# A change to a kernel

A Trainium2 kernel in Tile. Each change is traced through the code before it is run; then its result is given, and at the end why.

## The inputs

From the reference program:

~~~python
D_MODEL = 1024
BATCH = 1
SEQ = 1024
DEPTH = 1
N_MEM = 256
D_MIX = D_MODEL
ML_HEADS = 4
ML_DH = D_MIX // 2 // ML_HEADS
ML_W = ML_HEADS * ML_DH
ML_CHUNK = 64
CONV_W = 4
FX_HEADS = 8
FX_DH = (D_MIX - ML_W) // FX_HEADS
FX_W = FX_HEADS * FX_DH
Q_BLOCK = 128
X_HEADS = 4
X_DH = D_MODEL // X_HEADS
D_FF = 4 * D_MODEL
EPS = 1e-6
IN_SIZES = (2 * ML_W, ML_W, ML_W, ML_HEADS, ML_HEADS, FX_W, FX_W, FX_W, FX_HEADS)
IN_COLS = 4 * ML_W + 2 * ML_HEADS + 3 * FX_W + FX_HEADS
kernel_name = "hymba_mlstm_fox_hybrid"
_drawn_inputs = setup_inputs
def setup_inputs(seed: int = 0) -> dict:
    key = jax.random.key(seed)
    ks = jax.random.split(key, 24)
    f32 = jnp.float32
    def w(k, shape, fan_in):
        return jax.random.normal(k, shape, f32) * (fan_in ** -0.5)
    def gain(k, shape):
        return 1.0 + 0.1 * jax.random.normal(k, shape, f32)
    def small(k, shape):
        return 0.01 * jax.random.normal(k, shape, f32)
    return {
        "x": jax.random.normal(ks[0], (BATCH, SEQ, D_MODEL), f32),
        "mem": jax.random.normal(ks[1], (BATCH, N_MEM, D_MODEL), f32),
        "ln1": gain(ks[2], (DEPTH, D_MODEL)),
        "w_in": w(ks[3], (DEPTH, D_MODEL, IN_COLS), D_MODEL),
        "ml_conv_w": w(ks[4], (DEPTH, CONV_W, 2 * ML_W), CONV_W),
        "ml_conv_b": small(ks[5], (DEPTH, 2 * ML_W)),
        "ml_b_i": small(ks[6], (DEPTH, ML_HEADS)),
        "ml_b_f": 3.0 + 0.1 * jax.random.normal(ks[7], (DEPTH, ML_HEADS), f32),
        "ml_norm": gain(ks[8], (DEPTH, ML_W)),
        "fx_b_f": 3.0 + 0.1 * jax.random.normal(ks[9], (DEPTH, FX_HEADS), f32),
        "w_out": w(ks[10], (DEPTH, D_MIX, D_MODEL), D_MIX),
        "ln_x": gain(ks[11], (DEPTH, D_MODEL)),
        "ln_mem": gain(ks[12], (DEPTH, D_MODEL)),
        "w_xq": w(ks[13], (DEPTH, D_MODEL, D_MODEL), D_MODEL),
        "w_xkv": w(ks[14], (DEPTH, D_MODEL, 2 * D_MODEL), D_MODEL),
        "w_xo": w(ks[15], (DEPTH, D_MODEL, D_MODEL), D_MODEL),
        "ln2": gain(ks[16], (DEPTH, D_MODEL)),
        "w_ff1": w(ks[17], (DEPTH, D_MODEL, D_FF), D_MODEL),
        "w_ff2": w(ks[18], (DEPTH, D_FF, D_MODEL), D_FF),
        "ln_f": gain(ks[19], (D_MODEL,)),
    }
def setup_inputs(seed=0):
    import zlib
    import numpy as np
    out = dict(_drawn_inputs(seed))
    spreads = {}
    factors = {'ml_conv_b': 8.0,
     'ml_b_i': 64.0,
     'ml_b_f': 30.192,
     'fx_b_f': 31.696,
     'ln_x': 5.23,
     'ln_mem': 3.704}
    for name, (base, spread) in spreads.items():
        noise = np.random.default_rng([zlib.crc32(name.encode()), seed]).standard_normal(out[name].shape)
        drawn = base * np.exp(spread * noise) if base else spread * noise
        out[name] = __import__('jax').numpy.asarray(drawn.astype(out[name].dtype))
    for name, factor in factors.items():
        out[name] = (out[name] * factor).astype(out[name].dtype)
    return out
~~~

## The kernel

This version passes the check below. Lines that stand in the diff are not repeated here, as marked.

~~~python
from contextlib import ExitStack
import numpy as np
import concourse.bass as bass
import concourse.tile as tile
from concourse import mybir
from concourse._compat import with_exitstack
F32 = mybir.dt.float32
F32R = mybir.dt.float32r
AF = mybir.ActivationFunctionType
ALU = mybir.AluOpType
PSUM = bass.MemoryType.PSUM
DRAM = bass.MemoryType.DRAM
P = 128
T = 1024
TH = 512
D = 1024
KT = D // P
NM = 256
MLH = 4
FXH = 8
FXD = 64
XH = 4
DFF = 4096
EPS = 1e-6
BIG = 1e30
def log1p_poly(degree=11):
    n = 400
    t = np.cos(np.pi * (np.arange(n) + 0.5) / n)
    x = (t + 1) / 2
    c = np.polynomial.chebyshev.Chebyshev.fit(x, np.log1p(x) / x, degree - 1, domain=[0, 1])
    return [float(v) for v in c.convert(kind=np.polynomial.Polynomial).coef[::-1]]
@with_exitstack
def hybrid_layer(ctx: ExitStack, tc: tile.TileContext, a: dict, out: bass.AP):
    nc = tc.nc
    v, s, g = nc.vector, nc.scalar, nc.gpsimd
    pool = ctx.enter_context(tc.tile_pool(name="sb", bufs=1))
    psum = ctx.enter_context(tc.tile_pool(name="ps", bufs=1, space=PSUM))
    dram = ctx.enter_context(tc.tile_pool(name="dr", bufs=1, space=DRAM))
    count = [0]
    def name(tag):
        count[0] += 1
        return f"{tag}_{count[0]}"
    def sb(tag, shape, bufs, dt=F32):
# ... lines 44 to 61 stand in the diff
    ones = const("ones", [P, P])
# ... lines 63 to 70 stand in the diff
            s.activation(hi, src, AF.Copy)
            v.tensor_tensor(out=lo, in0=src, in1=hi.bitcast(F32), op=ALU.subtract)
        else:
# ... lines 74 to 83 stand in the diff
        nc.tensor.matmul(ps, w[1], x[0], start=first, stop=False)
        nc.tensor.matmul(ps, w[0], x[1], start=False, stop=False)
        nc.tensor.matmul(ps, w[0], x[0], start=False, stop=last)
# ... lines 87 to 99 stand in the diff
        v.tensor_tensor(out=out_, in0=y, in1=t, op=ALU.mult)
    def spread(ps, cols, n):
        for t in range(n):
            nc.tensor.matmul(ps[:, t * P : (t + 1) * P], cols[:, t : t + 1].broadcast_to([P, P]), ident, start=True, stop=True)
    def sum_cols(ps, src, n):
# ... lines 105 to 120 stand in the diff
        return rb
# ... lines 122 to 128 stand in the diff
        wv = both(w, lambda t: t.rearrange("p (k c) -> p k c", k=kn))
        for half, n in order or [(hf, n) for n in range(tiles) for hf in range(2)]:
            ps = mm()
            for k in range(kn):
                mm3(ps, both(wv, lambda t: t[:, k, n * P : (n + 1) * P]), both(x[half], lambda t: t[:, k]), k == 0, k == kn - 1)
            yield n, half, ps
    VEC = {}
    at = 0
# ... lines 137 to 156 stand in the diff
        split(wg[:, :, dst : dst + n_], wg[:, :, dst + 32 : dst + 32 + n_], wg_raw[:, :, src])
    lf = w4((GW, T))
    ii = w4((GW, T))
    for hf in range(2):
        ps = mm()
        for k in range(KT):
            for p_ in (1, 0):
# ... lines 164 to 170 stand in the diff
    s.activation(e, lf, AF.Abs)
    s.activation(e, e, AF.Exp, scale=-1.0)
    poly = log1p_poly()
    q = w4((GW, T))
    v.tensor_scalar(out=q, in0=e, scalar1=poly[0], scalar2=poly[1], op0=ALU.mult, op1=ALU.add)
    v.tensor_tensor(out=q, in0=q, in1=e, op=ALU.mult)
    for c in poly[2:]:
        v.scalar_tensor_tensor(out=q, in0=q, scalar=c, in1=e, op0=ALU.add, op1=ALU.mult)
    v.scalar_tensor_tensor(out=lf, in0=lf, scalar=0.0, in1=q, op0=ALU.min, op1=ALU.subtract)
    on = w4((GW, T))
    g.memset(on, 1.0)
    cum = e
    v.tensor_tensor_scan(out=cum, data0=on, data1=lf, initial=0.0, op0=ALU.mult, op1=ALU.add)
    rel = q
    v.tensor_tensor(out=rel, in0=ii, in1=cum, op=ALU.subtract)
    run = ii
    v.tensor_tensor_scan(out=run[0:MLH], data0=rel[0:MLH], data1=rel[0:MLH], initial=0.0, op0=ALU.max, op1=ALU.max)
    top = lf
    v.tensor_tensor(out=top[0:MLH], in0=cum[0:MLH], in1=run[0:MLH], op=ALU.add)
    neg = on
    v.tensor_scalar(out=neg[0:MLH], in0=run[0:MLH], scalar1=-1.0, scalar2=None, op0=ALU.mult)
    rows = dram.tile([16, T], F32, name="rows")
# ... lines 193 to 224 stand in the diff
            v.scalar_tensor_tensor(out=y, in0=z[:, j : j + T], scalar=vec[:, cw + j : cw + j + 1], in1=y, op0=ALU.mult, op1=ALU.add)
        t = z[:, 0:T]
        s.activation(t, y, AF.Tanh, scale=0.5)
        v.scalar_tensor_tensor(out=y, in0=t, scalar=1.0, in1=y, op0=ALU.add, op1=ALU.mult)
# ... lines 229 to 246 stand in the diff
                c0 = min(d0 * P, 256)
# ... lines 248 to 267 stand in the diff
            sum_cols(ps[:, 4:8], sq, 4)
            s.activation(dens[:, 4 * hf : 4 * hf + 4], ps[:, 0:4], AF.Abs)
# ... lines 270 to 276 stand in the diff
        rsqrt_cols(fac, sqs, 1.0 / P, 8)
        v.tensor_tensor(out=fac, in0=fac, in1=rd, op=ALU.mult)
        for hf in range(2):
            fb = sc()
            spread(fb, fac[:, 4 * hf : 4 * hf + 4], 4)
# ... lines 282 to 288 stand in the diff
    fqk = dram.tile([2, 2, 4, P, T], F32, name="fqk")
# ... lines 290 to 336 stand in the diff
                pw = wid // npc
                mx = []
                for b in range(npc):
                    sp = sc()
                    cols = slice(b * pw, b * pw + max(pw, 256))
# ... lines 342 to 502 stand in the diff
        norm_split(x2[hf], VEC["ln2"], hi, lo)
# ... lines 504 to 527 stand in the diff
        ff_down(b, us)
# ... lines 529 to 535 stand in the diff
    f = lambda n: np.asarray(i[n])
    fm = lambda x: np.ascontiguousarray(x.T.reshape(8, 128, -1).transpose(1, 0, 2))
    vc = lambda x: x.reshape(-1, 128).T
    w_in = f("w_in")[0]
    o = np.cumsum([0, 1024, 512, 512, 4, 4, 512, 512, 512, 8])
# ... lines 541 to 546 stand in the diff
        + [f("ml_conv_w")[0].reshape(4, 8, 128).transpose(2, 1, 0).reshape(128, 32)]
        + [vc(f("ml_conv_b")[0]), vc(f("ml_norm")[0]), pad(f("ml_b_i")[0]), pad(np.concatenate([f("ml_b_f")[0], f("fx_b_f")[0]]))],
        axis=1,
    )
    xkv = f("w_xkv")[0]
    return {
        "x": fm(f("x")[0]),
        "mem": fm(f("mem")[0]),
# ... lines 555 to 563 stand in the diff
        "w_xo": stat(f("w_xo")[0]),
        "w_ff1": stat(f("w_ff1")[0]),
        "w_ff2": np.stack([stat(f("w_ff2")[0][512 * b : 512 * b + 512], 256) for b in range(8)]),
    }
def kernel(**inputs):
    import concourse.bacc as _bacc
    from concourse.bass_utils import run_bass_kernel_spmd as _run
    arrays = _layout(inputs)
# ... lines 572 to 578 stand in the diff
    return np.ascontiguousarray(y.transpose(2, 1, 0)).reshape(1, T, D)
~~~

## The check

Each version is built for the chip and then run in the instruction-level simulator with its race detector on. The run must end, and the outputs must be finite and agree with the reference within bounds. A version can fail by a data race, a semaphore race, a deadlock, NaN or inf, wrong values, a read of memory that it has not written, or a refusal by the build. The simulator fills memory that was never written with NaN and refuses most reads of bytes that still belong to an earlier tile. Tile gives a tile its slot at its first write; tiles of one tag take their slots in the order in which the code first writes them, while other ready work may be reordered; a deadlock over slots is found when the kernel is built. The race detector takes semaphore waits and drains, with what follows from them, as order. Queue order serves between TensorE's matmuls and transposes, except in the row-tile case below; on another engine it does not order a compute instruction's write after an earlier compute instruction's read, whatever the distance. It also counts as data races, when nothing orders them, two engines on one PSUM bank and 32-partition quadrant, reads included; two matmuls from different row tiles of one tiling mode into one bank and quadrant; and two Pool instructions in which different Q7 cores both read or both write the same 16 partitions, the cores being counted from each operand's start partition. A wait on an engine's compute instruction covers its earlier compute instructions. Most reads of SBUF or PSUM bytes last written under another tensor's name are refused, padding included.

## Change 1, to the kernel above

~~~diff
--- before.py
+++ after.py
@@ -44,18 +44,24 @@
         return pool.tile(shape, dt, tag=tag, name=name(tag), bufs=bufs)
     def act(dt=F32R):
         return sb("act", [P, 8, TH], 6, dt)
+    BUFS = dict(a=2, b=2, c=2, d=2, e=2, f=2, g=1, p=2)
     def w4(shape=(P, 1024), dt=F32):
-        return sb("w4", list(shape), 9, dt)
-    def w2(shape=(P, 512), dt=F32):
-        return sb("w2", list(shape), 8, dt)
-    def col(n=1):
-        return sb("col", [P, 8], 16)[:, :n]
+        t = sb("w4", [P, 1024], 9, dt)[: shape[0]]
+        return t.rearrange("p (a b) -> p a b", b=shape[2]) if len(shape) == 3 else t
+    def z4():
+        return sb("z4", [P, T + 3], 2)
+    def w2(tag, n=512, dt=F32, p=P):
+        return sb("r_" + tag, [P, 512], BUFS[tag], dt)[:p, :n]
+    def col(tag, n=1, bufs=3):
+        return sb("c_" + tag, [P, 8], bufs)[:, :n]
     def sc():
-        return psum.tile([P, 512], F32, tag="sc", name=name("sc"), bufs=4)
+        return psum.tile([P, 512], F32, tag="sc", name=name("sc"), bufs=3)
     def tp():
         return psum.tile([P, 512], F32, tag="tp", name=name("tp"), bufs=2)
     def mm():
         return psum.tile([P, 512], F32, tag="mm", name=name("mm"), bufs=2)
+    def ov_():
+        return psum.tile([P, 512], F32, tag="ov", name=name("ov"), bufs=1)
     def const(n, shape, dt=F32):
         return pool.tile(shape, dt, tag=n, name=n, bufs=1)
     load = nc.sync.dma_start
@@ -63,8 +69,8 @@
     g.memset(ones, 1.0)
     ident = const("ident", [P, P])
     g.affine_select(out=ident, in_=ones, pattern=[[-1, P]], compare_op=ALU.is_equal, fill=0.0, base=0, channel_multiplier=1)
-    eps = const("eps", [P, 1])
-    g.memset(eps, EPS)
+    half = const("half", [P, 8])
+    g.memset(half, -0.5)
     vec = const("vec", [P, a["vec"].shape[1]])
     def split(hi, lo, src, scale=None):
         if scale is None:
@@ -74,10 +80,10 @@
             s.activation(hi, src, AF.Copy, scale=scale)
             v.scalar_tensor_tensor(out=lo, in0=src, scalar=scale, in1=hi.bitcast(F32), op0=ALU.mult, op1=ALU.subtract)
     def weights(src):
-        raw = sb("wr", [P, 1024], 3)
+        raw = sb("wr", [P, 1024], 2)
         load(raw, src)
-        hi = sb("wh", [P, 1024], 4, F32R)
-        lo = sb("wl", [P, 1024], 4, F32R)
+        hi = sb("wh", [P, 1024], 3, F32R)
+        lo = sb("wl", [P, 1024], 3, F32R)
         split(hi, lo, raw)
         return hi, lo
     def mm3(ps, w, x, first, last):
@@ -87,13 +93,11 @@
     def both(pair, f):
         return f(pair[0]), f(pair[1])
     def rsqrt_cols(out_, sums, scale, n):
-        var = col(n)
+        var = col("var", n)
         v.tensor_scalar(out=var, in0=sums, scalar1=scale, scalar2=EPS, op0=ALU.mult, op1=ALU.add)
-        root = col(n)
-        s.activation(root, var, AF.Sqrt)
-        y = col(n)
-        v.reciprocal(y, root)
-        t = col(n)
+        y = col("y", n)
+        g.tensor_tensor(out=y, in0=var, in1=half[:, :n], op=ALU.pow)
+        t = col("t", n)
         v.tensor_tensor(out=t, in0=y, in1=y, op=ALU.mult)
         v.tensor_tensor(out=t, in0=t, in1=var, op=ALU.mult)
         v.tensor_scalar(out=t, in0=t, scalar1=-0.5, scalar2=1.5, op0=ALU.mult, op1=ALU.add)
@@ -105,16 +109,16 @@
         for t in range(n):
             nc.tensor.matmul(ps[:, t : t + 1], src[:, t * P : (t + 1) * P], ones[:, 0:1], start=True, stop=True)
     def norm_spread(x, n=TH):
-        acc = w2((P, n))
+        acc = w2("b", n)
         for k in range(KT):
-            sq = acc if k == 0 else w2((P, n))
+            sq = acc if k == 0 else w2("c", n)
             s.activation(sq, x[:, k], AF.Square)
             if k:
                 v.tensor_tensor(out=acc, in0=sq, in1=acc, op=ALU.add)
         nt = n // P
         ps = tp()
         sum_cols(ps, acc, nt)
-        r = col(nt)
+        r = col("r", nt)
         rsqrt_cols(r, ps[:, :nt], 1.0 / D, nt)
         rb = tp()
         spread(rb, r, nt)
@@ -122,7 +126,7 @@
     def norm_split(x, gain, hi, lo, n=TH):
         rb = norm_spread(x, n)
         for k in range(KT):
-            h = w2((P, n))
+            h = w2("f", n)
             v.scalar_tensor_tensor(out=h, in0=x[:, k], scalar=vec[:, gain + k : gain + k + 1], in1=rb[:, :n], op0=ALU.mult, op1=ALU.mult)
             split(hi[:, k], lo[:, k], h)
     def proj(w, x, tiles, kn=KT, order=None):
@@ -137,20 +141,56 @@
     for n_, w_ in (("ln1", 8), ("ln_x", 8), ("ln_mem", 8), ("ln2", 8), ("ln_f", 8), ("conv_w", 32), ("conv_b", 8), ("ml_norm", 4), ("b_i", 1), ("b_f", 1)):
         VEC[n_] = at
         at += w_
+    load(vec, a["vec"])
+    kxd = dram.tile([XH, P, 2, 2, NM], F32, name="kxd")
+    vxd = dram.tile([XH, P, 2, 2, NM], F32, name="vxd")
+    def mem_norm():
+        xm = act(F32).rearrange("p a b -> p (a b)")[:, : KT * NM].rearrange("p (k c) -> p k c", k=KT)
+        load(xm, a["mem"])
+        hm = act().rearrange("p a b -> p (a b)").rearrange("p (e k c) -> p e k c", e=2, k=KT)
+        norm_split(xm, VEC["ln_mem"], hm[:, 0], hm[:, 1], NM)
+        return hm
+    def mem_keys(hm, n):
+        w = both(weights(a["w_xk"][n]), lambda t: t.rearrange("p (k c) -> p k c", k=KT))
+        ps = mm()
+        for k in range(KT):
+            mm3(ps[:, :NM], both(w, lambda t: t[:, k]), (hm[:, 0, k], hm[:, 1, k]), k == 0, k == KT - 1)
+        hi, lo = w2("p", NM, F32R), w2("p", NM, F32R)
+        split(hi, lo, ps[:, :NM])
+        load(kxd[n // 2, :, 0, n % 2], hi.bitcast(F32))
+        load(kxd[n // 2, :, 1, n % 2], lo.bitcast(F32))
+    def mem_values(hm, c):
+        pss = [mm(), mm()]
+        for i in range(4):
+            w = both(weights(a["w_xv"][c, i]), lambda t: t.rearrange("p (k c) -> p k c", k=2))
+            for t in range(2):
+                for k in range(2 * i, 2 * i + 2):
+                    x = (hm[:, 0, k, t * P : (t + 1) * P], hm[:, 1, k, t * P : (t + 1) * P])
+                    mm3(pss[t], x, both(w, lambda z: z[:, k % 2]), k == 0, k == KT - 1)
+        for t in range(2):
+            ps = pss[t]
+            hi, lo = w2("p", dt=F32R), w2("p", dt=F32R)
+            split(hi, lo, ps)
+            for e in range(2):
+                load(vxd[2 * c + e, :, 0, t], hi[:, e * NM : (e + 1) * NM].bitcast(F32))
+                load(vxd[2 * c + e, :, 1, t], lo[:, e * NM : (e + 1) * NM].bitcast(F32))
+    hm = mem_norm()
     xs = [act(F32), act(F32)]
     h = [(act(), act()), (act(), act())]
     for k in range(KT):
         load(xs[0][:, k], a["x"][:, k, 0:TH])
-        if k == 0:
-            load(vec, a["vec"])
     for k in range(0, KT, 4):
         load(xs[1][:, k : k + 4], a["x"][:, k : k + 4, TH:])
     for hf in range(2):
         norm_split(xs[hf], VEC["ln1"], *h[hf])
+    for n in range(8):
+        mem_keys(hm, n)
+    for n in range(2):
+        mem_values(hm, n)
     GW = 12
     wg_raw = const("wg_raw", [P, KT, 16])
     load(wg_raw, a["w_gate"])
-    wg = const("wg", [P, KT, P], F32R)
+    wg = w4((P, KT, P), F32R)
     g.memset(wg.bitcast(F32), 0.0)
     for src, dst in ((slice(0, 4), 0), (slice(4, 16), 64)):
         n_ = src.stop - src.start
@@ -164,7 +204,7 @@
                 nc.tensor.matmul(ps, wg[:, k], h[hf][p_][:, k], start=k == 0 and p_ == 1, stop=k == KT - 1 and p_ == 0)
         sl = slice(hf * TH, hf * TH + TH)
         for dst, q, b in ((ii, 0, "b_i"), (lf, 64, "b_f")):
-            t = w2((GW, TH))
+            t = w2("g", TH, p=GW)
             s.activation(t, ps[q + 32 : q + 32 + GW], AF.Copy)
             v.scalar_tensor_tensor(out=dst[:, sl], in0=ps[q : q + GW], scalar=vec[0:GW, VEC[b] : VEC[b] + 1], in1=t, op0=ALU.add, op1=ALU.add)
     e = w4((GW, T))
@@ -193,32 +233,34 @@
     load(rows[0:12, :], rel)
     load(rows[12:16, :], neg[0:MLH])
     gcol = const("gcol", [P, 8, GW])
+    ncol = const("ncol", [P, 8, FXH])
     emc = const("emc", [P, 8, MLH])
     tps = tp()
     for j in range(8):
         nc.tensor.transpose(tps[:, j * GW : (j + 1) * GW], rel[:, j * P : (j + 1) * P], ident[:GW, :GW])
     v.tensor_copy(gcol.rearrange("p a b -> p (a b)"), tps[:, : 8 * GW])
+    v.tensor_scalar(out=ncol, in0=gcol[:, :, MLH:], scalar1=-1.0, scalar2=None, op0=ALU.mult)
     tps = tp()
     for j in range(8):
         nc.tensor.transpose(tps[:, j * MLH : (j + 1) * MLH], top[0:MLH, j * P : (j + 1) * P], ident[:MLH, :MLH])
     s.activation(emc.rearrange("p a b -> p (a b)"), tps[:, : 8 * MLH], AF.Exp, scale=-1.0)
     def token_major(w_src, sink):
-        ws = [weights(w_src[c]) for c in range(4)]
-        ws = [both(w, lambda t: t.rearrange("p (k c) -> p k c", k=2)) for w in ws]
-        for t in range(8):
-            hf, tt = divmod(t, 4)
-            ps = mm()
-            for k in range(KT):
-                x = both(h[hf], lambda z: z[:, k, tt * P : (tt + 1) * P])
-                mm3(ps, x, both(ws[k // 2], lambda z: z[:, k % 2]), k == 0, k == KT - 1)
-            sink(t, ps)
+        for c in range(2):
+            ws = [both(weights(w_src[c, i]), lambda t: t.rearrange("p (k c) -> p k c", k=4)) for i in range(2)]
+            for t in range(8):
+                hf, tt = divmod(t, 4)
+                ps = mm()[:, 0:256]
+                for k in range(KT):
+                    x = both(h[hf], lambda z: z[:, k, tt * P : (tt + 1) * P])
+                    mm3(ps, x, both(ws[k // 4], lambda z: z[:, k % 4]), k == 0, k == KT - 1)
+                sink(t, c, ps)
     def conv_silu(n, hi, lo):
         w = weights(a["w_in"][n])
-        z = sb("z", [P, T + 3], 2)
+        z = z4()
         g.memset(z[:, 0:3], 0.0)
         for _, hf, ps in proj(w, h, 1):
             s.activation(z[:, 3 + hf * TH : 3 + hf * TH + TH], ps, AF.Copy)
-        y = w4()
+        y = z4()[:, :T]
         cw = VEC["conv_w"] + 4 * n
         v.tensor_scalar(out=y, in0=z[:, 0:T], scalar1=vec[:, cw : cw + 1], scalar2=vec[:, VEC["conv_b"] + n : VEC["conv_b"] + n + 1], op0=ALU.mult, op1=ALU.add)
         for j in range(1, 4):
@@ -229,18 +271,18 @@
         split(hi, lo, y, 0.5)
     mix = dram.tile([2, 2, P, KT, TH], F32, name="mix")
     mv = (act(), act())
-    def mv_sink(t, ps):
-        split(mv[0][:, t], mv[1][:, t], ps)
+    def mv_sink(t, c, ps):
+        split(mv[0][:, t, c * 256 : c * 256 + 256], mv[1][:, t, c * 256 : c * 256 + 256], ps)
     def ml_head(hd, q, k, og):
-        fac = col(8)
+        fac = col("fac", 8)
         nums = []
-        dens = col(8)
-        sqs = col(8)
+        dens = col("dens", 8)
+        sqs = col("sqs", 8)
         for hf in range(2):
-            nmb = w2()
+            nmb = w2("a")
             load(nmb, rows[12 + hd : 13 + hd, hf * TH : hf * TH + TH].broadcast_to([P, TH]))
-            num = tp()
-            acc = w2()
+            num = ov_()
+            acc = w2("b")
             last = 4 * hf + 3
             for j in range(last + 1):
                 d0 = max(0, j - 4 * hf)
@@ -248,20 +290,20 @@
                 sp = sc()
                 ks = both(k, lambda z: z[:, j * P : (j + 1) * P])
                 mm3(sp[:, c0:], ks, both(q, lambda z: z[:, hf * TH + c0 : hf * TH + TH]), True, True)
-                wt = acc if j == 0 else w2()
+                wt = acc if j == 0 else w2("c")
                 s.activation(wt[:, c0:], nmb[:, c0:], AF.Exp, bias=gcol[:, j, hd : hd + 1])
                 if j >= 4 * hf:
                     n_ = d0 * P + P - c0
                     g.affine_select(out=wt[:, c0 : c0 + n_], in_=wt[:, c0 : c0 + n_], pattern=[[1, n_]], compare_op=ALU.is_ge, fill=0.0, base=c0 - d0 * P, channel_multiplier=-1)
                 v.scalar_tensor_tensor(out=wt[:, c0:], in0=sp[:, c0:], scalar=float(P) ** -0.5, in1=wt[:, c0:], op0=ALU.mult, op1=ALU.mult)
-                wh, wl = w2(dt=F32R), w2(dt=F32R)
+                wh, wl = w2("d", dt=F32R), w2("e", dt=F32R)
                 split(wh[:, c0:], wl[:, c0:], wt[:, c0:])
                 if j:
                     g.tensor_tensor(out=acc[:, c0:], in0=wt[:, c0:], in1=acc[:, c0:], op=ALU.add)
                 mm3(num[:, c0:], both(mv, lambda z: z[:, j, hd * P : (hd + 1) * P]), (wh[:, c0:], wl[:, c0:]), j == 0, j == last)
-            nsb = w4()[:, :TH]
+            nsb = w2("f")
             s.activation(nsb, num, AF.Copy)
-            sq = w2()
+            sq = w2("g")
             s.activation(sq, num, AF.Square)
             ps = sc()
             sum_cols(ps[:, 0:4], acc, 4)
@@ -270,7 +312,7 @@
             v.tensor_copy(sqs[:, 4 * hf : 4 * hf + 4], ps[:, 4:8])
             nums.append(nsb)
         v.tensor_tensor(out=dens, in0=dens, in1=emc[:, :, hd], op=ALU.max)
-        rd = col(8)
+        rd = col("rd", 8)
         v.reciprocal(rd, dens)
         v.tensor_tensor(out=sqs, in0=sqs, in1=rd, op=ALU.mult)
         v.tensor_tensor(out=sqs, in0=sqs, in1=rd, op=ALU.mult)
@@ -282,7 +324,7 @@
             y = nums[hf]
             v.scalar_tensor_tensor(out=y, in0=y, scalar=vec[:, VEC["ml_norm"] + hd : VEC["ml_norm"] + hd + 1], in1=fb, op0=ALU.mult, op1=ALU.mult)
             v.scalar_tensor_tensor(out=y, in0=og[:, hf * TH : hf * TH + TH], scalar=1.0, in1=y, op0=ALU.add, op1=ALU.mult)
-            yh, yl = w2(dt=F32R), w2(dt=F32R)
+            yh, yl = w2("p", dt=F32R), w2("p", dt=F32R)
             split(yh, yl, y, 0.5)
             load(mix[hf, 0, :, hd], yh.bitcast(F32))
             load(mix[hf, 1, :, hd], yl.bitcast(F32))
@@ -290,47 +332,56 @@
     def fx_project(which, n):
         w = weights(a["w_in"][12 + 4 * which + n])
         for _, hf, ps in proj(w, h, 1):
-            hi, lo = w2(dt=F32R), w2(dt=F32R)
+            hi, lo = w2("p", dt=F32R), w2("p", dt=F32R)
             split(hi, lo, ps, FXD ** -0.5 if which == 0 else None)
             load(fqk[which, 0, n, :, hf * TH : hf * TH + TH], hi.bitcast(F32))
             load(fqk[which, 1, n, :, hf * TH : hf * TH + TH], lo.bitcast(F32))
-    for hd in range(MLH):
+    fvd = dram.tile([8, P, 2, 512], F32, name="fvd")
+    def fv_sink(t, c, ps):
+        o = w2("p", dt=F32R).rearrange("p (h c) -> p h c", h=4)
+        split(o[:, :, 0:FXD], o[:, :, FXD:], ps.rearrange("p (h c) -> p h c", h=4))
+        load(fvd[t, :, c], o.rearrange("p h c -> p (h c)").bitcast(F32))
+    def ml_project(hd):
         q = (w4(dt=F32R), w4(dt=F32R))
         k = (w4(dt=F32R), w4(dt=F32R))
         conv_silu(hd, *q)
         conv_silu(MLH + hd, *k)
-        if hd == 0:
-            token_major(a["w_mv"], mv_sink)
         og = w4()
         for _, hf, ps in proj(weights(a["w_in"][8 + hd]), h, 1):
             s.activation(og[:, hf * TH : hf * TH + TH], ps, AF.Tanh, scale=0.5)
-        ml_head(hd, q, k, og)
+        return q, k, og
+    token_major(a["w_mv"], mv_sink)
+    ready = ml_project(0)
+    for hd in range(MLH):
+        ml_head(hd, *ready)
+        if hd < MLH - 1:
+            ready = ml_project(hd + 1)
+        else:
+            token_major(a["w_fv"], fv_sink)
         fx_project(0, hd)
         fx_project(1, hd)
-    fv = [act(), act()]
-    def fv_sink(t, ps):
-        o = fv[t // 4].rearrange("p a b -> p (a b)").rearrange("p (j h c) -> p j h c", j=4, h=FXH)[:, t % 4]
-        pv = ps.rearrange("p (h c) -> p h c", h=FXH)
-        split(o[:, :, 0:FXD], o[:, :, FXD:], pv)
-    token_major(a["w_fv"], fv_sink)
-    fvv = [t.rearrange("p a b -> p (a b)").rearrange("p (j h c) -> p j h c", j=4, h=FXH) for t in fv]
+    fv = []
+    for t in range(8):
+        o = w4(dt=F32R)
+        load(o.bitcast(F32), fvd[t].rearrange("p a b -> p (a b)"))
+        fv.append(o.rearrange("p (h c) -> p h c", h=FXH))
     def fx_head(hd, om):
         n, e = divmod(hd, 2)
         rng = slice(e * FXD, e * FXD + FXD)
-        qs, kh, kl = w4(dt=F32R), w4(dt=F32R), w4(dt=F32R)
+        hs = act().rearrange("p a b -> p (a b)").rearrange("p (i c) -> p i c", i=4)
+        qs, kh, kl = hs[:, 0], hs[:, 1], hs[:, 2]
         for t, which, parts in ((qs, 0, (0, 1)), (kh, 1, (0, 0)), (kl, 1, (1, 1))):
             for r, part in enumerate(parts):
                 load(t[r * FXD : (r + 1) * FXD].bitcast(F32), fqk[which, part, n, rng, :])
-        ncb = w4()
+        ncb = hs[:, 3].bitcast(F32)
         load(ncb, rows[4 + hd : 5 + hd, :].broadcast_to([P, T]))
         for hf in range(2):
             pt = act(F32).rearrange("p a b -> p (a b)").rearrange("p (i c) -> p i c", i=4)
             for d in range(4):
                 i = 4 * hf + d
                 wid = (i + 1) * P
-                z = w4()
-                cc = col()
-                v.tensor_scalar(out=cc, in0=gcol[:, i, 4 + hd : 5 + hd], scalar1=-1.0, scalar2=None, op0=ALU.mult)
+                z = z4()[:, :T]
+                cc = ncol[:, i, hd : hd + 1]
                 g.tensor_scalar(out=z[:, :wid], in0=ncb[:, :wid], scalar1=1.0, scalar2=cc, op0=ALU.mult, op1=ALU.add)
                 g.affine_select(out=z[:, wid - P : wid], in_=z[:, wid - P : wid], pattern=[[-1, P]], compare_op=ALU.is_ge, fill=-BIG, base=0, channel_multiplier=1)
                 npc = 1 if wid <= 512 else 2
@@ -342,161 +393,144 @@
                     qt = qs[:, i * P : (i + 1) * P]
                     nc.tensor.matmul(sp[:, : max(pw, 256)], qt, kl[:, cols], start=True, stop=False)
                     nc.tensor.matmul(sp[:, : max(pw, 256)], qt, kh[:, cols], start=False, stop=True)
-                    m = col()
+                    m = col("mx", bufs=8)
                     v.tensor_tensor_reduce(out=pt[:, d, b * pw : (b + 1) * pw], in0=sp[:, :pw], in1=z[:, b * pw : (b + 1) * pw], scale=-1.0, scalar=3e38, op0=ALU.add, op1=ALU.min, accum_out=m)
                     mx.append(m)
                 m = mx[0]
                 if npc == 2:
                     v.tensor_tensor(out=m, in0=mx[0], in1=mx[1], op=ALU.min)
-                den = col()
+                den = col("den", bufs=4)
                 s.activation(pt[:, d, :wid], pt[:, d, :wid], AF.Exp, bias=m, scale=-1.0, accum_out=den)
-                rden = col()
+                rden = col("rden", bufs=4)
                 v.reciprocal(rden, den)
                 g.tensor_scalar(out=pt[:, d, :wid], in0=pt[:, d, :wid], scalar1=rden, scalar2=1.0, op0=ALU.mult, op1=ALU.mult)
             last = 4 * hf + 3
-            ov = mm()
+            ov = ov_()
             for j in range(last + 1):
                 d0 = max(0, j - 4 * hf)
                 c0 = min(d0 * P, 256)
                 ps = tp()
                 for d in range(d0, 4):
                     nc.tensor.transpose(ps[:, d * P : (d + 1) * P], pt[:, d, j * P : (j + 1) * P], ident)
-                ph, pl = w2(dt=F32R), w2(dt=F32R)
+                ph, pl = w2("d", dt=F32R), w2("e", dt=F32R)
                 if d0 == 3:
                     g.memset(ph[:, 256:384].bitcast(F32), 0.0)
                     g.memset(pl[:, 256:384].bitcast(F32), 0.0)
                 split(ph[:, d0 * P :], pl[:, d0 * P :], ps[:, d0 * P :])
-                vt = fvv[j // 4][:, j % 4, hd]
+                vt = fv[j][:, hd]
                 nc.tensor.matmul(ov[:, c0:], vt, pl[:, c0:], start=j == 0, stop=False)
                 nc.tensor.matmul(ov[:, c0:], vt, ph[:, c0:], start=False, stop=j == last)
-            t = w2()
+            t = w2("g")
             s.activation(t[0:FXD], ov[FXD:], AF.Copy)
-            v.tensor_tensor(out=om[rng, hf * TH : hf * TH + TH], in0=ov[0:FXD], in1=t[0:FXD], op=ALU.add)
-    kxd = dram.tile([4, P, 4, NM], F32, name="kxd")
-    vxd = dram.tile([4, P, 1024], F32, name="vxd")
-    def mem_norm():
-        xm = act(F32).rearrange("p a b -> p (a b)")[:, : KT * NM].rearrange("p (k c) -> p k c", k=KT)
-        load(xm, a["mem"])
-        hm = act().rearrange("p a b -> p (a b)").rearrange("p (e k c) -> p e k c", e=2, k=KT)
-        norm_split(xm, VEC["ln_mem"], hm[:, 0], hm[:, 1], NM)
-        return hm
-    def mem_keys(hm, n):
-        w = both(weights(a["w_xk"][n]), lambda t: t.rearrange("p (k c) -> p k c", k=KT))
-        ps = mm()
-        for k in range(KT):
-            mm3(ps[:, :NM], both(w, lambda t: t[:, k]), (hm[:, 0, k], hm[:, 1, k]), k == 0, k == KT - 1)
-        hi, lo = w2((P, NM), F32R), w2((P, NM), F32R)
-        split(hi, lo, ps[:, :NM])
-        load(kxd[n // 4, :, n % 4], hi.bitcast(F32))
-        load(kxd[2 + n // 4, :, n % 4], lo.bitcast(F32))
-    def mem_values(hm, c):
-        ws = [both(weights(a["w_xv"][c, i]), lambda t: t.rearrange("p (k c) -> p k c", k=2)) for i in range(4)]
-        for t in range(2):
-            ps = mm()
-            for k in range(KT):
-                x = (hm[:, 0, k, t * P : (t + 1) * P], hm[:, 1, k, t * P : (t + 1) * P])
-                mm3(ps, x, both(ws[k // 2], lambda z: z[:, k % 2]), k == 0, k == KT - 1)
-            hi, lo = w2(dt=F32R), w2(dt=F32R)
-            split(hi, lo, ps)
-            load(vxd[t, :, c * 512 : (c + 1) * 512], hi.bitcast(F32))
-            load(vxd[2 + t, :, c * 512 : (c + 1) * 512], lo.bitcast(F32))
+            v.tensor_tensor(out=om[hf][rng], in0=ov[0:FXD], in1=t[0:FXD], op=ALU.add)
+    x1d = dram.tile([2, P, KT, TH], F32, name="x1d")
+    def mix_load(k0):
+        out_ = []
+        for hf in range(2):
+            t = act().rearrange("p (e k) c -> p e k c", e=2)
+            for p_ in range(2):
+                load(t[:, p_].bitcast(F32), mix[hf, p_, :, k0 : k0 + 4])
+            out_.append((t[:, 0], t[:, 1]))
+        return out_
+    def out_proj(part, src, hf, sink):
+        for c in range(4):
+            w = both(weights(a["w_out"][part, c]), lambda t: t.rearrange("p (k c) -> p k c", k=4))
+            for e in range(2):
+                for hf_ in hf:
+                    ps = mm()
+                    for k in range(4):
+                        mm3(ps, both(w, lambda t: t[:, k, e * P : (e + 1) * P]), both(src[hf_], lambda t: t[:, k]), k == 0, k == 3)
+                    sink(2 * c + e, hf_, ps)
+    def half_sink(n, hf, ps):
+        t = w2("p")
+        load(t, a["x"][:, n, hf * TH : hf * TH + TH])
+        v.tensor_tensor(out=t, in0=ps, in1=t, op=ALU.add)
+        load(x1d[hf, :, n], t)
     for hd in range(FXH):
         if hd % 2 == 0:
-            om = w4()
+            om = [w2("f"), w2("f")]
         fx_head(hd, om)
-        if hd == 0:
-            hm = mem_norm()
         if hd % 2:
             for hf in range(2):
-                hi, lo = w2(dt=F32R), w2(dt=F32R)
-                split(hi, lo, om[:, hf * TH : hf * TH + TH])
+                hi, lo = w2("p", dt=F32R), w2("p", dt=F32R)
+                split(hi, lo, om[hf])
                 load(mix[hf, 0, :, MLH + hd // 2], hi.bitcast(F32))
                 load(mix[hf, 1, :, MLH + hd // 2], lo.bitcast(F32))
-        if hd < 6:
-            for n in range(8):
-                if n * 6 // 8 == hd:
-                    mem_keys(hm, n)
-        else:
-            mem_values(hm, hd - 6)
-    x1d = dram.tile([2, P, KT, TH], F32, name="x1d")
-    def residual_proj(w_src, src, base, keep):
-        outs = []
-        for hf in range(2):
-            y = act(F32)
-            for n in range(KT):
-                for _, _, ps in proj(weights(w_src[n]), src, 1, order=[(hf, 0)]):
-                    t = w2()
-                    load(t, base(hf, n))
-                    v.tensor_tensor(out=y[:, n], in0=ps, in1=t, op=ALU.add)
-                    if keep is not None:
-                        load(keep[hf, :, n], y[:, n])
-            outs.append(y)
-        return outs
-    mx_ = []
-    for hf in range(2):
-        hi, lo = act(), act()
-        for p_, t in enumerate((hi, lo)):
-            load(t.bitcast(F32), mix[hf, p_])
-        mx_.append((hi, lo))
-    x1 = residual_proj(a["w_out"], mx_, lambda hf, n: a["x"][:, n, hf * TH : hf * TH + TH], x1d)
+    out_proj(0, mix_load(0), (0, 1), half_sink)
+    mix_fx = mix_load(MLH)
+    x1 = []
+    for hf in range(2):
+        y = act(F32)
+        def full_sink(n, hf, ps):
+            t = w2("p")
+            load(t, x1d[hf, :, n])
+            v.tensor_tensor(out=y[:, n], in0=ps, in1=t, op=ALU.add)
+            load(x1d[hf, :, n], y[:, n])
+        out_proj(1, mix_fx, (hf,), full_sink)
+        x1.append(y)
     h2 = []
     for hf in range(2):
         hi, lo = act(), act()
         norm_split(x1[hf], VEC["ln_x"], hi, lo)
         h2.append((hi, lo))
-    kx, vx = [], []
-    for i in range(4):
-        t = w4((P, 4, NM), F32R)
-        load(t.bitcast(F32), kxd[i])
-        kx.append(t)
-    for i in range(4):
-        t = w4(dt=F32R)
-        load(t.bitcast(F32), vxd[i])
-        vx.append(t)
-    def cross_q(hf):
-        hi, lo = act(), act()
-        for n in range(KT):
-            for _, _, ps in proj(weights(a["w_xq"][n]), h2, 1, order=[(hf, 0)]):
-                split(hi[:, n], lo[:, n], ps, 1.0 / 16.0)
-        return hi, lo
-    def cross_attend(q, hf):
+    def cross_head(hd, hf, oh, ol):
+        kx, vx = w4(dt=F32R), w4(dt=F32R)
+        load(kx.bitcast(F32), kxd[hd].rearrange("p e k c -> p (e k c)"))
+        load(vx.bitcast(F32), vxd[hd].rearrange("p e m c -> p (e m c)"))
+        kx, vx = (t.rearrange("p (e k c) -> p e k c", e=2, k=2) for t in (kx, vx))
+        vx_parts = (vx[:, 0], vx[:, 1])
+        q = []
+        for kk in range(2):
+            t = w4(dt=F32R).rearrange("p (e c) -> p e c", e=2)
+            for _, _, ps in proj(weights(a["w_xq"][2 * hd + kk]), h2, 1, order=[(hf, 0)]):
+                split(t[:, 0], t[:, 1], ps, 1.0 / 16.0)
+            q.append((t[:, 0], t[:, 1]))
+        pts = [(w2("d", dt=F32R), w2("e", dt=F32R)) for _ in range(2)]
+        for ip in range(2):
+            pr = w2("a")
+            den, rden, mxc = col("den", 2, 4), col("rden", 2, 4), col("mx", 2, 8)
+            sp = sc()
+            for ii_ in range(2):
+                tok = slice((2 * ip + ii_) * P, (2 * ip + ii_ + 1) * P)
+                for kk in range(2):
+                    n = 2 * hd + kk
+                    mm3(sp[:, ii_ * NM : (ii_ + 1) * NM], both(q[kk], lambda z: z[:, tok]), (kx[:, 0, kk], kx[:, 1, kk]), kk == 0, kk == 1)
+            v.tensor_reduce(out=mxc, in_=sp.rearrange("p (h c) -> p h c", h=2), axis=mybir.AxisListType.X, op=ALU.max, negate=True)
+            for ii_ in range(2):
+                c = slice(ii_ * NM, (ii_ + 1) * NM)
+                s.activation(pr[:, c], sp[:, c], AF.Exp, bias=mxc[:, ii_ : ii_ + 1], accum_out=den[:, ii_ : ii_ + 1])
+            v.reciprocal(rden, den)
+            for ii_ in range(2):
+                c = slice(ii_ * NM, (ii_ + 1) * NM)
+                g.tensor_scalar(out=pr[:, c], in0=pr[:, c], scalar1=rden[:, ii_ : ii_ + 1], scalar2=1.0, op0=ALU.mult, op1=ALU.mult)
+            ps = tp()
+            for m in range(2):
+                for ii_ in range(2):
+                    nc.tensor.transpose(ps[:, (2 * m + ii_) * P : (2 * m + ii_ + 1) * P], pr[:, ii_ * NM + m * P : ii_ * NM + (m + 1) * P], ident)
+            for m in range(2):
+                th, tl = pts[m]
+                split(th[:, ip * 256 : ip * 256 + 256], tl[:, ip * 256 : ip * 256 + 256], ps[:, m * 256 : m * 256 + 256])
+        for kk in range(2):
+            n = 2 * hd + kk
+            ov = ov_()
+            for m in range(2):
+                mm3(ov, both(vx_parts, lambda z: z[:, m, kk * P : (kk + 1) * P]), pts[m], m == 0, m == 1)
+            split(oh[:, n], ol[:, n], ov)
+    os_ = []
+    for hf in range(2):
         oh, ol = act(), act()
         for hd in range(XH):
-            pts = [(w2(dt=F32R), w2(dt=F32R)) for _ in range(2)]
-            for ip in range(2):
-                pr = w2()
-                den, rden, mxc = col(2), col(2), col(2)
-                sp = sc()
-                for ii_ in range(2):
-                    tok = slice((2 * ip + ii_) * P, (2 * ip + ii_ + 1) * P)
-                    for kk in range(2):
-                        n = 2 * hd + kk
-                        mm3(sp[:, ii_ * NM : (ii_ + 1) * NM], both(q, lambda z: z[:, n, tok]), (kx[n // 4][:, n % 4], kx[2 + n // 4][:, n % 4]), kk == 0, kk == 1)
-                v.tensor_reduce(out=mxc, in_=sp.rearrange("p (h c) -> p h c", h=2), axis=mybir.AxisListType.X, op=ALU.max, negate=True)
-                for ii_ in range(2):
-                    c = slice(ii_ * NM, (ii_ + 1) * NM)
-                    s.activation(pr[:, c], sp[:, c], AF.Exp, bias=mxc[:, ii_ : ii_ + 1], accum_out=den[:, ii_ : ii_ + 1])
-                v.reciprocal(rden, den)
-                for ii_ in range(2):
-                    c = slice(ii_ * NM, (ii_ + 1) * NM)
-                    v.tensor_scalar(out=pr[:, c], in0=pr[:, c], scalar1=rden[:, ii_ : ii_ + 1], scalar2=None, op0=ALU.mult)
-                ps = tp()
-                for m in range(2):
-                    for ii_ in range(2):
-                        nc.tensor.transpose(ps[:, (2 * m + ii_) * P : (2 * m + ii_ + 1) * P], pr[:, ii_ * NM + m * P : ii_ * NM + (m + 1) * P], ident)
-                for m in range(2):
-                    th, tl = pts[m]
-                    split(th[:, ip * 256 : ip * 256 + 256], tl[:, ip * 256 : ip * 256 + 256], ps[:, m * 256 : m * 256 + 256])
-            for kk in range(2):
-                n = 2 * hd + kk
-                ov = mm()
-                for m in range(2):
-                    mm3(ov, (vx[m][:, n * P : (n + 1) * P], vx[2 + m][:, n * P : (n + 1) * P]), pts[m], m == 0, m == 1)
-                split(oh[:, n], ol[:, n], ov)
-        return oh, ol
-    qs_ = [cross_q(0), cross_q(1)]
-    os_ = [cross_attend(qs_[0], 0), cross_attend(qs_[1], 1)]
-    x2 = residual_proj(a["w_xo"], os_, lambda hf, n: x1d[hf, :, n], None)
+            cross_head(hd, hf, oh, ol)
+        os_.append((oh, ol))
+    x2 = []
+    for hf in range(2):
+        y = act(F32)
+        for n in range(KT):
+            for _, _, ps in proj(weights(a["w_xo"][n]), os_, 1, order=[(hf, 0)]):
+                t = w2("p")
+                load(t, x1d[hf, :, n])
+                v.tensor_tensor(out=y[:, n], in0=ps, in1=t, op=ALU.add)
+        x2.append(y)
     h3 = []
     for hf in range(2):
         hi, lo = act(), act()
@@ -504,24 +538,31 @@
         h3.append((hi, lo))
     NB = 8
     def ff_up(b):
-        us = []
-        for n in range(4):
-            uh, ul = w4(dt=F32R), w4(dt=F32R)
-            for _, hf, ps in proj(weights(a["w_ff1"][4 * b + n]), h3, 1):
+        us = [(w4(dt=F32R), w4(dt=F32R)) for _ in range(4)]
+        ws = {}
+        order = [(n, hf) for n in range(4) for hf in range(2)]
+        if b == 0:
+            order = [(n, hf) for hf in range(2) for n in range(3)] + order[6:]
+        for n, hf in order:
+            if n not in ws:
+                ws[n] = weights(a["w_ff1"][4 * b + n])
+            for _, _, ps in proj(ws[n], h3, 1, order=[(hf, 0)]):
                 sl = slice(hf * TH, hf * TH + TH)
-                r = w2()
+                r = w2("a")
                 s.activation(r, ps, AF.Relu)
                 v.tensor_tensor(out=r, in0=r, in1=r, op=ALU.mult)
-                split(uh[:, sl], ul[:, sl], r)
-            us.append((uh, ul))
+                split(us[n][0][:, sl], us[n][1][:, sl], r)
         return us
     def ff_down(b, us):
-        ws = [both(weights(a["w_ff2"][b, c]), lambda t: t.rearrange("p (k c) -> p k c", k=4)) for c in range(4)]
         order = [(n, hf) for n in range(KT) for hf in range(2)] if b < NB - 1 else [(n, hf) for hf in range(2) for n in range(KT)]
+        at = None
         for n, hf in order:
+            if at != n // 2:
+                at = n // 2
+                w = both(weights(a["w_ff2"][b, at]), lambda t: t.rearrange("p (k c) -> p k c", k=4))
             ps = mm()
             for k in range(4):
-                mm3(ps, both(ws[n // 2], lambda t: t[:, k, (n % 2) * P : (n % 2 + 1) * P]), both(us[k], lambda t: t[:, hf * TH : hf * TH + TH]), k == 0, k == 3)
+                mm3(ps, both(w, lambda t: t[:, k, (n % 2) * P : (n % 2 + 1) * P]), both(us[k], lambda t: t[:, hf * TH : hf * TH + TH]), k == 0, k == 3)
             v.tensor_tensor(out=x2[hf][:, n], in0=ps, in1=x2[hf][:, n], op=ALU.add)
     for b in range(NB):
         us = ff_up(b)
@@ -529,7 +570,7 @@
     for hf in range(2):
         rb = norm_spread(x2[hf])
         for k in range(KT):
-            y = w2()
+            y = w2("f")
             v.scalar_tensor_tensor(out=y, in0=x2[hf][:, k], scalar=vec[:, VEC["ln_f"] + k : VEC["ln_f"] + k + 1], in1=rb, op0=ALU.mult, op1=ALU.mult)
             load(out[:, k, hf * TH : hf * TH + TH], y)
 def _layout(i):
@@ -541,6 +582,7 @@
     part = lambda n: w_in[:, o[n] : o[n + 1]]
     stat = lambda w, c=128: np.ascontiguousarray(w.reshape(w.shape[0] // 128, 128, w.shape[1] // c, c).transpose(2, 1, 0, 3)).reshape(w.shape[1] // c, 128, -1)
     mov = lambda w: np.ascontiguousarray(w.reshape(4, 2, 128, 512).transpose(0, 2, 1, 3)).reshape(4, 128, 1024)
+    mov4 = lambda w: np.ascontiguousarray(w.reshape(2, 4, 128, 2, 256).transpose(3, 0, 2, 1, 4)).reshape(2, 2, 128, 1024)
     pad = lambda x: np.pad(x, (0, 128 - x.size))[:, None]
     vec = np.concatenate(
         [vc(f(n).reshape(-1)) for n in ("ln1", "ln_x", "ln_mem", "ln2", "ln_f")]
@@ -555,9 +597,9 @@
         "vec": np.ascontiguousarray(vec),
         "w_gate": np.ascontiguousarray(np.concatenate([part(3), part(4), part(8)], axis=1).reshape(8, 128, 16).transpose(1, 0, 2)),
         "w_in": np.concatenate([stat(part(n)) for n in (0, 2, 5, 6)]),
-        "w_mv": mov(part(1)),
-        "w_fv": mov(part(7)),
-        "w_out": stat(f("w_out")[0]),
+        "w_mv": mov4(part(1)),
+        "w_fv": mov4(part(7)),
+        "w_out": np.stack([stat(f("w_out")[0][512 * e : 512 * e + 512], 256) for e in range(2)]),
         "w_xq": stat(f("w_xq")[0]),
         "w_xk": stat(np.ascontiguousarray(xkv[:, :1024])),
         "w_xv": np.stack([mov(np.ascontiguousarray(xkv[:, 1024 + 512 * c : 1536 + 512 * c])) for c in range(2)]),
@@ -572,7 +614,7 @@
     nc = _bacc.Bacc("TRN2", target_bir_lowering=False, num_devices=1)
     aps = {n: nc.dram_tensor(n, x.shape, mybir.dt.from_np(x.dtype), kind="ExternalInput").ap() for n, x in arrays.items()}
     out = nc.dram_tensor("out", [P, KT, T], F32, kind="ExternalOutput").ap()
-    with tile.TileContext(nc) as tc:
+    with tile.TileContext(nc, schedule_with_timeline_sim=True) as tc:
         hybrid_layer(tc, aps, out)
     r = _run(nc, [arrays], core_ids=[0])
     y = r.results[0]["out"]
~~~

### Trace

1. Hunks in order.
   - Helpers: `w4` gives one [P,1024] shape. `z4` is new with 2 buffers. `w2` splits into tags a to g and p, and `col` into named tags. PSUM becomes sc 3, tp 2, mm 2, ov 1.
   - `half` replaces `eps`. `wr` drops to 2 buffers and `wh`/`wl` to 3. `rsqrt_cols` uses a Pool `pow`.
   - The norms use tags b, c, f. The memory keys and values move to the front, with new `kxd`/`vxd` shapes. `wg` becomes a w4 tile.
   - `ncol` is added. `token_major` works in two column halves. `conv_silu` uses z4 twice. `ml_head` and `fx_project` get new tags.
   - `ml_project` runs a head ahead. V for the fx heads goes through `fvd`. `fx_head` loads into one act tile.
   - The output projection is split in two. Cross attention runs per head. The feed-forward weights are taken lazily. `_layout` gains `mov4` and a new `w_out`. The scheduler takes `schedule_with_timeline_sim=True`.

2. PSUM: 3+2+2+1 = 8 banks of 2 KiB, exactly the 8 that exist. `mem_values` holds `pss = [mm(), mm()]` open together. Each is its own bank, so the `start` of one cannot clear the bits of the other. `k == 0` occurs once per t and `k == 7` at i=3. `ov_` has one buffer: the next `num` waits for the two activations that read the last one, and both precede it in the code.

3. SBUF, bytes per partition.
   - act 6*16384 = 98304; w4 9*4096 = 36864; z4 2*4128 = 8256 (4108 padded to 32).
   - w2: six tags of 2, g 1, p 2 = 15*2048 = 30720. wr 8192; wh and wl 24576.
   - col: eight tags of 3 plus mx 8, den 4, rden 4 = 40*32 = 1280.
   - Constants: ones and ident 1024, half 32, vec 86 columns 352, wg_raw 512, gcol 384, ncol 256, emc 128 = 2688.
   - Sum: 210880. The Trainium skill's SBUF page gives about 208 KiB usable, 212992. The margin is about 2,000 bytes. The old total by the same count is 98304+36864+16384+512+8256+12288+32768+6528 = 211904, so the new one is smaller than one that fits.

4. Do the act slots run out anywhere?
   - Start: xm, hm, xs0, xs1, h0 hi, h0 lo fill six. h1 hi takes xm's slot, free after `norm_split(xm...)`. h1 lo takes xs0's, free after the first half's norm. hm, xs1 and four h are six.
   - `mv` adds two after hm and xs1 are done: 4+2.
   - fx: one `hs`, then `pt` twice, once h and mv have ended.
   - Output: mix_load(0) 2, mix_fx 2, x1 2. h2 4 beside x1 2.
   - Cross: h2 4 and os 2. In the second half h2[0] is no longer read, giving h2 2 and os 4. x2 2 with os 4; then h3 4 with x2 2. The maximum is 6 throughout.

5. w4, nine slots. Gates: wg, lf, ii, e, q, on = 6. `ml_project` needs 5; for head hd+1 its first four take free slots, and its fifth waits on tiles whose last reader is `ml_head(hd)`, earlier in the code. `fv` holds 8 through all fx heads, and `fx_head` no longer takes any. Cross takes 4. Each `us` takes 8, with `ff_down(b)` before the next block.

6. Small tags.
   - In `ml_head`, `nums` holds two f tiles, of 2. `om` holds two f. `pts` holds two d and two e. `q` and `k` in `conv_silu` are w4, while z and y fill both z4 slots. Mixed names for z4 in `fx_head` are harmless, since `z[:, :wid]` is written before it is read.
   - Weights: `token_major` keeps 2 sets; `ff_up(0)` keeps n = 0, 1, 2, exactly 3, and n = 3 follows once they finish. First writes of `us` still run 0, 1, 2, 3.
   - In every tag, tiles needed at one point of the code fit, and slots are taken in code order, so the oldest unfinished instruction can always proceed. No slot cycle appears.

7. Is `g.tensor_tensor(out=y, in0=var, in1=half[:, :n], op=ALU.pow)` legal? `var` is written by VectorE from PSUM sums into SBUF, and `half` by memset. Pool touches SBUF only, which meets the Trainium skill's PSUM rule for GpSimd. Whether Pool takes `pow` the Trainium skill does not say; this stays a residual risk. Value: var^-0.5, then `1.5 - 0.5*var*y*y`, a Newton step. var includes EPS, so it is positive and the power finite. The name `half` in `proj` is that function's own local.

8. `mov4` gives [c, i, p, kk, col] with input row (4i+kk)*128+p and output column 256c+col. `ws[k // 4][:, k % 4]` reads exactly that. mv lands at `c * 256`, and head hd reads `hd * P`. In `fv_sink`, 4 heads of 64 become [hi 64, lo 64]; `fvd[t, :, c]` puts heads 4c to 4c+3 in order, and `fv[j][:, hd]` is head hd's 128 columns. The rows match.

9. `ncol` negates `gcol[:, :, 4:12]`, eight columns, so `ncol[:, i, hd]` equals the old `-gcol[:, i, 4+hd]`. `hs` has four 1024-float rows: three loaded in both 64-partition halves, the fourth by broadcast. All 128 partitions are written before use.

10. Memory: key tile n goes to `kxd[n // 2, :, part, n % 2]`, read as `kx[:, part, kk]` with n = 2hd+kk. Value chunk c, half e, goes to head 2c+e, read as `vx[:, part][:, m, ...]`. The generator evaluates `(kx, vx)` before rebinding. `load(vec)` now precedes `mem_norm`, the first reader of the gains.

11. Output projection: `w_out[e]` holds rows 512e onward, and `stat(.,256)` gives four [128, 4*256] tiles. `n = 2*c + e` picks output block n. Part 0 meets mix rows 0..3 (ml), part 1 rows 4..7 (fx). `half_sink` stores x plus part 0. `full_sink` loads it, adds part 1 into y, and stores y to the same bytes. Could that store overtake the load? It reads y, which the add made from the loaded t, so the chain orders it. The closure's `y` is used in the same trip.

12. New Pool work in `cross_head`, `g.tensor_scalar` on `pr`, starts at partition 0 like its neighbours, so each core keeps its own partitions. The scores' two column groups in `sp` are closed in turn; the second `start` clears bits, not data. The Exp pieces follow the reduce on the same bank through Tile's waits.

13. `ff_down` renews `w` when n // 2 changes: for b = 7 that is eight loads, with the same data and indices. Lazily taken weights lie in code order.

14. Weighing: slots, banks, bytes, layouts and write-before-read all close. The riskiest new access is the rewrite of `x1d` in `full_sink`, closed by `v.tensor_tensor(out=y[:, n], in0=ps, in1=t, op=ALU.add)`. What remains is Pool's `pow` and the scheduler option. The forecast is a pass.

Verdict before the run: it passes the check (chance of passing: 85 in 100).

### Result

The version passed the check.

## Why change 1 passed

A near version deadlocked:

~~~text
DeadlockException: Deadlock detected!
Tile r_p_1864_8745 (needed by I-8746, InstDMACopy from kernel.py::534) is waiting for a slot of tag 'r_p' of pool 'sb' (bufs=2); all of that tag's slots are held by r_p_1854_8677, r_p_1859_8711.
Tile w4_1628_7445 (needed by I-7477, InstActivation from kernel.py::80) is waiting for a slot of tag 'w4' of pool 'sb' (bufs=9); all of that tag's slots are held by w4_1613_7393, w4_1614_7395, w4_1615_7397, w4_1616_7399, w4_1617_7401, w4_1618_7403, w4_1619_7405, w4_1620_7407, w4_1623_7411.
[cut]
~~~

From that version to this one (the hunks that bear on the fault; 2 others are left out):

~~~diff
--- before.py
+++ after.py
@@ -143,6 +143,6 @@
         at += w_
     load(vec, a["vec"])
-    kxd = dram.tile([4, P, 4, NM], F32, name="kxd")
-    vxd = dram.tile([4, P, 1024], F32, name="vxd")
+    kxd = dram.tile([XH, P, 2, 2, NM], F32, name="kxd")
+    vxd = dram.tile([XH, P, 2, 2, NM], F32, name="vxd")
     def mem_norm():
         xm = act(F32).rearrange("p a b -> p (a b)")[:, : KT * NM].rearrange("p (k c) -> p k c", k=KT)
@@ -473,14 +474,10 @@
         norm_split(x1[hf], VEC["ln_x"], hi, lo)
         h2.append((hi, lo))
-    kx, vx = [], []
-    for i in range(4):
-        t = w4((P, 4, NM), F32R)
-        load(t.bitcast(F32), kxd[i])
-        kx.append(t)
-    for i in range(4):
-        t = w4(dt=F32R)
-        load(t.bitcast(F32), vxd[i])
-        vx.append(t)
     def cross_head(hd, hf, oh, ol):
+        kx, vx = w4(dt=F32R), w4(dt=F32R)
+        load(kx.bitcast(F32), kxd[hd].rearrange("p e k c -> p (e k c)"))
+        load(vx.bitcast(F32), vxd[hd].rearrange("p e m c -> p (e m c)"))
+        kx, vx = (t.rearrange("p (e k c) -> p e k c", e=2, k=2) for t in (kx, vx))
+        vx_parts = (vx[:, 0], vx[:, 1])
         q = []
         for kk in range(2):
@@ -498,5 +495,5 @@
                 for kk in range(2):
                     n = 2 * hd + kk
-                    mm3(sp[:, ii_ * NM : (ii_ + 1) * NM], both(q[kk], lambda z: z[:, tok]), (kx[n // 4][:, n % 4], kx[2 + n // 4][:, n % 4]), kk == 0, kk == 1)
+                    mm3(sp[:, ii_ * NM : (ii_ + 1) * NM], both(q[kk], lambda z: z[:, tok]), (kx[:, 0, kk], kx[:, 1, kk]), kk == 0, kk == 1)
             v.tensor_reduce(out=mxc, in_=sp.rearrange("p (h c) -> p h c", h=2), axis=mybir.AxisListType.X, op=ALU.max, negate=True)
             for ii_ in range(2):
@@ -518,5 +515,5 @@
             ov = ov_()
             for m in range(2):
-                mm3(ov, (vx[m][:, n * P : (n + 1) * P], vx[2 + m][:, n * P : (n + 1) * P]), pts[m], m == 0, m == 1)
+                mm3(ov, both(vx_parts, lambda z: z[:, m, kk * P : (kk + 1) * P]), pts[m], m == 0, m == 1)
             split(oh[:, n], ol[:, n], ov)
     os_ = []
~~~

The easiest place to break was the `w4` tag, bufs=9, in cross attention.

The near version filled `kx` and `vx` with eight `w4` tiles before the heads and read them through the last one. One slot stayed free. `cross_head` then needs two `q` tiles together, because the scores read both `q[kk]`. The message lists the nine holders: `w4_1613` to `w4_1620`, eight consecutive numbers, and `w4_1623`. Counting calls of `name`, 1621 and 1622 are `oh` and `ol`, 1623 is the first `q` tile, 1624 to 1627 are its weights and `mm()`, and 1628 is the second `q` tile. That one waits on its first write, the scaled activation in `split`, already in the first head. No holder can be released before it.

Here `kx, vx = w4(dt=F32R), w4(dt=F32R)` stands inside `cross_head`. With `kxd` and `vxd` laid out by head, one tile each carries both parts, so a head holds 2 + 2 = 4 of 9.

The `r_p` line is likely a consequence: residual loads ahead of outputs that never come.

The rule, that a tile waits for a free slot of its tag at its first write, comes from the check's text and the message. The build finds this, so no program reaches a chip.

The trace in hindsight. The forecast was right. Step 5 decided it: "Cross takes 4", against nine slots. It is terse, but it is the exact count that the near version fails, 8 + 2 = 10. One detail in step 7 is too broad: `rsqrt_cols` gets PSUM sums only from `norm_spread`, while `ml_head` passes `sqs`, an SBUF tile. `var` lies in SBUF either way, so the conclusion holds. The sums in step 3, 210880 and 211904 bytes, recount.

Step 14 named the rewrite of `x1d` as the riskiest access, while the near run broke on `w4` slots.

Step 7 left the Pool `pow` open, and step 14 the scheduler option. The pass settles both for build and simulator; a chip was not run.

To carry over. When long-lived tiles share a tag with per-iteration tiles, count those held across the loop plus those one iteration needs at once against `bufs`. Do this especially where a change moves loads into or out of the loop.
